# A change to a kernel

A Trainium2 kernel in raw Bass. Each change is traced through the code before it is run; then its result is given, and at the end why.

## The inputs

From the reference program:

~~~python
D_MODEL = 2048
BATCH = 1
SEQ = 256
DEPTH = 1
N_META = 16
GRID_W = 64
ROW_WIN = 8
COL_WIN = 16
NA_HEAD_DIM = 64
NA_WIDTH = D_MODEL // 2
NA_HEADS = NA_WIDTH // NA_HEAD_DIM
SSM_WIDTH = D_MODEL // 2
SSM_GROUP = 16
SSM_GROUPS = SSM_WIDTH // SSM_GROUP
SSM_STATE = 64
DT_MIN = 1e-3
DT_MAX = 1e-1
D_FF = ((8 * D_MODEL // 3 + 255) // 256) * 256
CONV_W = 3
RMS_EPS = 1e-6
IN_SPLITS = [NA_WIDTH, 2 * NA_WIDTH, 3 * NA_WIDTH, 3 * NA_WIDTH + SSM_WIDTH,
             3 * NA_WIDTH + SSM_WIDTH + D_MODEL]
IN_COLS = 3 * NA_WIDTH + SSM_WIDTH + 2 * D_MODEL
kernel_name = "hybrid_natten_s5_convffn_encoder"
_drawn_inputs = setup_inputs
def setup_inputs(seed: int = 0) -> dict:
    key = jax.random.key(seed)
    ks = jax.random.split(key, 24)
    f32 = jnp.float32
    G, N, C = SSM_GROUPS, SSM_STATE, SSM_GROUP
    def nrm(k, shape, scale):
        return jax.random.normal(k, shape, f32) * scale
    n_idx = jnp.arange(N, dtype=f32)
    lam_re = -0.5 + 0.01 * jax.random.normal(ks[5], (DEPTH, 2, G, N), f32)
    lam_im = math.pi * n_idx + 0.01 * jax.random.normal(ks[6], (DEPTH, 2, G, N), f32)
    log_step = jax.random.uniform(ks[7], (DEPTH, 2, G), f32, math.log(DT_MIN), math.log(DT_MAX))
    b_scale = (2.0 * C) ** -0.5
    c_scale = (2.0 * N) ** -0.5
    return {
        "x": nrm(ks[0], (BATCH, SEQ, D_MODEL), 1.0),
        "meta_tokens": nrm(ks[1], (N_META, D_MODEL), 1.0),
        "norm1_g": 1.0 + nrm(ks[2], (DEPTH, D_MODEL), 0.02),
        "w_in": nrm(ks[3], (DEPTH, D_MODEL, IN_COLS), D_MODEL ** -0.5),
        "na_rpb": nrm(ks[4], (DEPTH, NA_HEADS, 2 * ROW_WIN - 1, 2 * COL_WIN - 1), 0.02),
        "ssm_lam_re": lam_re,
        "ssm_lam_im": lam_im,
        "ssm_log_step": log_step,
        "ssm_b_re": nrm(ks[8], (DEPTH, 2, G, N, C), b_scale),
        "ssm_b_im": nrm(ks[9], (DEPTH, 2, G, N, C), b_scale),
        "ssm_c_re": nrm(ks[10], (DEPTH, 2, G, C, N), c_scale),
        "ssm_c_im": nrm(ks[11], (DEPTH, 2, G, C, N), c_scale),
        "ssm_d": nrm(ks[12], (DEPTH, SSM_WIDTH), 1.0),
        "w_glu": nrm(ks[13], (DEPTH, SSM_WIDTH, SSM_WIDTH), SSM_WIDTH ** -0.5),
        "w_proj_na": nrm(ks[14], (DEPTH, NA_WIDTH, D_MODEL), NA_WIDTH ** -0.5),
        "w_proj_ssm": nrm(ks[15], (DEPTH, SSM_WIDTH, D_MODEL), SSM_WIDTH ** -0.5),
        "w_out": nrm(ks[16], (DEPTH, D_MODEL, D_MODEL), D_MODEL ** -0.5),
        "norm2_g": 1.0 + nrm(ks[17], (DEPTH, D_MODEL), 0.02),
        "w_up": nrm(ks[18], (DEPTH, D_MODEL, 2 * D_FF), D_MODEL ** -0.5),
        "conv_w": nrm(ks[19], (DEPTH, CONV_W, D_FF), CONV_W ** -0.5),
        "conv_b": nrm(ks[20], (DEPTH, D_FF), 0.01),
        "w_down": nrm(ks[21], (DEPTH, D_FF, D_MODEL), D_FF ** -0.5),
        "final_g": 1.0 + nrm(ks[22], (D_MODEL,), 0.02),
    }
def setup_inputs(seed=0):
    import zlib
    import numpy as np
    out = dict(_drawn_inputs(seed))
    spreads = {}
    factors = {'norm1_g': 8.0,
     'na_rpb': 23.808,
     'ssm_lam_re': 64.0,
     'ssm_lam_im': 27.286,
     'ssm_log_step': 25.911,
     'ssm_b_re': 39.76,
     'ssm_b_im': 39.432,
     'ssm_c_re': 39.392,
     'ssm_c_im': 39.568,
     'norm2_g': 3.647,
     'conv_b': 23.946,
     'final_g': 7.971}
    for name, (base, spread) in spreads.items():
        noise = np.random.default_rng([zlib.crc32(name.encode()), seed]).standard_normal(out[name].shape)
        drawn = base * np.exp(spread * noise) if base else spread * noise
        out[name] = __import__('jax').numpy.asarray(drawn.astype(out[name].dtype))
    for name, factor in factors.items():
        out[name] = (out[name] * factor).astype(out[name].dtype)
    return out
~~~

## The kernel

This version passes the check below. Parts that the changes do not touch are left out, as marked.

~~~python
import math
from contextlib import ExitStack
import numpy as np
import concourse.bass as bass
from concourse import mybir
D_MODEL = 2048
SEQ = 256
N_META = 16
GRID_W = 64
ROW_WIN = 8
COL_WIN = 16
DH = 64
HEADS = (D_MODEL // 2) // DH
HALF = D_MODEL // 2
GROUP = 16
GROUPS = HALF // GROUP
STATE = 64
D_FF = ((8 * D_MODEL // 3 + 255) // 256) * 256
EPS = 1e-6
SEED = 4
DIRS = 2
P = 128
L = N_META + SEQ
LIVE = N_META - 2
NL = L - LIVE
KT = D_MODEL // P
KH = HALF // P
FT = D_FF // P
DEPTH = 4
UNIT = 1024
CB = 256
UKT = UNIT // CB
G_SCAN = 6
G_SSM = 2
G_ATT = 2 * KT // 2 - G_SCAN - G_SSM
CHUNK = 4
NCH = L // CHUNK
PAIRS = GROUPS // 2
SCAN_STEPS = 6
WSLOTS = 4
GSLOTS = 4
PB = P // (2 * GROUP)
PPU = PAIRS // (4 * G_SSM)
GRID_ROWS = SEQ // GRID_W
# ... lines 45 to 50 left out
EWIN = GRID_ROWS + QROWS * (SEQ // P - 1)
# ... lines 52 to 56 left out
def encoder_block(nc, x, meta, norm1_g, w_in, rpb, lam_re, lam_im, log_step, b_re, b_im, c_re, c_im,
                  ssm_d, w_glu, w_proj_na, w_proj_ssm, w_out, norm2_g, w_up, conv_w, conv_b, w_down,
                  final_g, out):
    F = mybir.dt.float32
    R = mybir.dt.float32r
    ACT = mybir.ActivationFunctionType
    ALU = mybir.AluOpType
    AX = mybir.AxisListType
    ds = bass.ds
    q_d = nc.dram_tensor("q_scratch", [KH, P, NL], F, kind="Internal").ap()
    k_d = nc.dram_tensor("k_scratch", [KH, P, L], F, kind="Internal").ap()
    v_d = nc.dram_tensor("v_scratch", [L, HALF], F, kind="Internal").ap()
    xT_d = nc.dram_tensor("xT_scratch", [P, KT * L], F, kind="Internal").ap()
    pad_d = nc.dram_tensor("rpb_scratch", [HEADS * DROWS, PADW], F, kind="Internal").ap()
    skew_d = nc.dram_tensor("skew_scratch", [GRID_W, HEADS * DROWS, GRID_W], F, kind="Internal").ap()
    ctx = ExitStack()
    with ctx:
        def sem(name):
            return ctx.enter_context(nc.semaphore(name))
        base = (nc.sbuf_base + 31) // 32 * 32
        cursor = [base]
        def keep(name, shape, dt=F):
            t = nc.alloc_sbuf_tensor_at(name, shape, dt, offset=cursor[0])
            cursor[0] += (int(np.prod(shape[1:])) * 4 + 31) // 32 * 32
            return t
# ... lines 82 to 88 stand in the diff
        vm = nc.alloc_sbuf_tensor_at("v_meta", [N_META, KH, P], F, offset=o_tr)
        o_sq = cursor[0]
        sq = keep("square_ring", [P, 2, L])
        rstd = keep("rstd", [P, L])
        ident = keep("ident", [P, P])
        ones = keep("ones", [P, P])
        gains = keep("gains", [P, 2 * KT])
        cvw = keep("conv_params", [P, 4 * FT])
        mask = keep("col_mask", [P, GRID_W])
        stat = keep("att_stats", [P, 4, 2, 2])
        arena = (cursor[0] + 31) // 32 * 32
        def at(name, off, shape, dt=F):
            assert off % 32 == 0 and arena + off + int(np.prod(shape[1:])) * 4 <= nc.sbuf_usable_end, (name, off)
            return nc.alloc_sbuf_tensor_at(name, shape, dt, offset=arena + off)
        xtok = at("x_tokens", 0, [P, 3, D_MODEL])
        X = at("scan_states", 0, [P, NCH + 1, 2 * DIRS, PAIRS])
        gate_ssm = at("gate_ssm", 0, [P, KT, NL])
        ygh = at("gelu_hi", 16512, [P, KH, NL], R)
        ygl = at("gelu_lo", 16512 + 8256, [P, KH, NL], R)
        o_y = 35328
        yT = at("y_ssm", o_y, [P, KH, L])
        x0T = at("x_feature_major", o_y, [P, KT, L])
        braw = at("b_raw", 24576, [P, 2, DIRS * PAIRS, GROUP])
        o_u = o_y + KH * L * 4
# ... lines 113 to 116 left out
        anh = at("attn_hi", o_u, [P, KH, NL], R)
        anl = at("attn_lo", o_u + 8256, [P, KH, NL], R)
        o_p = o_u + 8704 + 10240
        BB = at("b_bar", o_p, [P, DIRS * PAIRS, 3, GROUP])
# ... lines 121 to 126 left out
        cnat = at("c_rows", o_r, [P, DIRS, KH, 2, STATE])
# ... lines 128 to 132 left out
        btmp = at("b_tmp", 0, [P, 2, UNIT])
        grow = at("gain_rows", o_r + 18976, [2 * KT, P])
        crow = at("conv_rows", o_r + 19488, [2 * FT, 2, P])
# ... lines 136 to 144 left out
        WT = at("w_tr", o_g + 8192, [P, 2, 2 * DIRS, P])
        pwW = at("pow_in", o_r + 21088, [P, DIRS * PAIRS, 2, CHUNK])
        gate_na = at("gate_na", o_g, [P, KT, NL])
        t1v = nc.alloc_sbuf_tensor_at("t1_v", [P, 320], F, offset=o_sq)
        t2v = nc.alloc_sbuf_tensor_at("t2_v", [P, 320], F, offset=o_sq + 1280)
        qm = nc.alloc_sbuf_tensor_at("q_meta", [P, KH, 2], F, offset=o_sq + 2560)
        km = nc.alloc_sbuf_tensor_at("k_meta", [P, KH, N_META], F, offset=o_sq + 2624)
# ... lines 152 to 156 left out
        S = at("scores", o_a + 13472, [P, 2, 2, L])
        PT = at("probs_t", o_a + 17824, [P, 2, 2 * SEQ])
        PT2 = at("probs_t2", o_a + 21920, [N_META, 2, SEQ])
        sm = at("meta_scores", o_r + 5632, [2, 2, KH, N_META])
        smx = nc.alloc_sbuf_tensor_at("meta_stats", [2, 4, HEADS], F, offset=o_tr + 4096)
        ptm = at("meta_probs_t", o_a + 25248, [N_META, 2 * HEADS])
        zh = at("z_hi", o_a, [P, KH, NL], R)
        zl = at("z_lo", o_a + 8256, [P, KH, NL], R)
        gt = at("glu_ring", o_a + 16512, [P, 4, NL])
        mt = at("mix_ring", o_a + 16512 + 4128, [P, 4, NL])
        ah = at("hidden_hi", 0, [P, FT, SEQ], R)
        al = at("hidden_lo", 45056, [P, FT, SEQ], R)
        cv = at("conv_ring", 90112, [P, 2, 2, SEQ])
# ... lines 170 to 179 stand in the diff
        s_gtp = sem("gains_transposed")
        s_gcp = sem("gains_copied")
        s_par = sem("params_loaded")
        s_fg = sem("final_gain_loaded")
        s_raw = [sem(f"unit_loaded_{i}") for i in range(DEPTH)]
        s_hi = sem("unit_hi_made")
        s_lo = sem("unit_split")
        s_used = sem("unit_consumed")
        s_const = sem("constants_made")
        s_xtp = sem("x_transposed")
        s_xt = sem("xT_copied")
# ... lines 191 to 257 left out
        s_gs = sem("gate_sigmoid_made")
        s_sg = sem("glu_gate_made")
        s_z = sem("z_made")
        s_zh = sem("z_hi_made")
        s_zl = sem("z_lo_made")
        s_mx = sem("mix_made")
        s_mh = sem("mix_hi_made")
        s_ml = sem("mix_lo_made")
        s_h1 = sem("h1_block_added")
        s_c = sem("conv_started")
        s_cd = sem("conv_made")
        s_ge = sem("hidden_gelu_made")
# ... lines 270 to 279 stand in the diff
        block = ctx.enter_context(nc.Block())
        U_U, U_V, U_K, U_Q, U_G = 0, 16, 32, 48, 64
        U_GLU = U_G + 64
        U_PROJ = U_GLU + 8
        U_OUT = U_PROJ + 32
        U_UP = U_OUT + 32
        U_DOWN = U_UP + 4 * FT
        U_END = U_DOWN + 2 * FT
        ITERS_IN = 2
        def kblock(w, col, kq):
            return w[kq * UKT * P:(kq + 1) * UKT * P, ds(col, CB)].rearrange("(t p) c -> p t c", p=P)
        def slot(ring, k):
            return ring[:, k % DEPTH, :]
        @block.sync
        def _(sp):
            for h in range(2):
                cs = slice(h * HALF, (h + 1) * HALF)
                sp.dma_start(xtok[0:N_META, 0, cs], meta[:, cs]).then_inc(s_x[h], 16)
                sp.dma_start(xtok[N_META:P, 0, cs], x[0, 0:P - N_META, cs]).then_inc(s_x[h], 16)
                sp.dma_start(xtok[:, 1, cs], x[0, P - N_META:2 * P - N_META, cs]).then_inc(s_x[h], 16)
                sp.dma_start(xtok[0:N_META, 2, cs], x[0, 2 * P - N_META:SEQ, cs]).then_inc(s_x[h], 16)
            def load(base_u, k, src):
                if isinstance(base_u, int) and base_u + k < DEPTH:
                    pass
                else:
                    sp.wait_ge(s_lo, base_u + (k - DEPTH + 1))
                dst = slot(raw, k)
                if len(src.shape) == 3:
                    dst = dst.rearrange("p (t c) -> p t c", t=src.shape[1])
                sp.dma_start(dst, src).then_inc(s_raw[k % DEPTH], 16)
            def load_in(first, col0, i, units=range(8)):
                for k in units:
                    load(first + 8 * i, k, kblock(w_in[0], i * (2 * CB) + (col0 + (k // 4) * CB), k % 4))
            load_in(U_U, 3 * HALF, 0, range(DEPTH))
            sp.wait_ge(s_xt, KT)
            sp.dma_start(xT_d, x0T[:, :, :].rearrange("p k t -> p (k t)")).then_inc(s_spill, 16)
            load_in(U_U, 3 * HALF, 0, range(DEPTH, 8))
            with sp.Fori(1, ITERS_IN) as i:
                load_in(U_U, 3 * HALF, i)
            with sp.Fori(0, ITERS_IN) as i:
                load_in(U_V, 2 * HALF, i)
            sp.wait_ge(s_pad2, 16)
            with sp.Fori(0, ITERS_IN) as i:
                for k in range(8):
                    load_in(U_K, HALF, i, (k,))
                    for n in range(GRID_W // (8 * ITERS_IN)):
                        c = i * (GRID_W // ITERS_IN) + (k * (GRID_W // (8 * ITERS_IN)) + n)
                        sp.dma_start(skew_d[ds(c, 1), :, :].rearrange("a r w -> (a r) w"),
                                     pad_d[:, ds((GRID_W - 1) - c, GRID_W)]).then_inc(s_pad3, 16)
            with sp.Fori(0, ITERS_IN) as i:
                load_in(U_Q, 0, i)
            with sp.Fori(0, 8) as i:
                load_in(U_G, 4 * HALF, i)
            for k in range(8):
                load(U_GLU, k, kblock(w_glu[0], (k // 2) * CB, k % 2))
            with sp.Fori(0, 4) as i:
                for k in range(8):
                    w = (w_proj_na, w_proj_ssm)[k % 4 // 2]
                    load(U_PROJ + 8 * i, k, kblock(w[0], i * (2 * CB) + (k // 4) * CB, k % 2))
            with sp.Fori(0, 4) as i:
                for k in range(8):
                    load(U_OUT + 8 * i, k, kblock(w_out[0], i * (2 * CB) + (k // 4) * CB, k % 4))
            with sp.Fori(0, FT // 4) as i:
# ... lines 343 to 352 stand in the diff
            sp.wait_ge(s_out, 32)
        def hi_unit(act, base_u, k):
            act.wait_ge(s_raw[k % DEPTH], base_u * 4 + 16 * (k // DEPTH + 1))
            if not (isinstance(base_u, int) and base_u + k < DEPTH):
                act.wait_ge(s_used, base_u + (k - DEPTH + 1))
            act.activation(slot(whi, k), slot(raw, k), ACT.Copy).then_inc(s_hi, 1)
        def lo_unit(pool, base_u, k):
            pool.wait_ge(s_hi, base_u + (k + 1))
            pool.tensor_tensor(slot(wlo, k), slot(raw, k), slot(whi, k).bitcast(F), ALU.subtract).then_inc(s_lo, 1)
        def split_loop(eng, unit, first, iters, per):
            with eng.Fori(0, iters) as i:
                for k in range(per):
                    unit(eng, (first + DEPTH) + per * i, k)
        def norm_lo(pool, which, n):
            with pool.Fori(0, KT // DEPTH) as i:
                for k in range(DEPTH):
                    pool.wait_ge(s_nh, DEPTH * i + (KT * which + k + 1))
                    pool.tensor_tensor(hnl[:, ds(DEPTH * i + k, 1), 0:n].rearrange("p k n -> p (k n)"), tr[:, k, 0:n],
                                       hnh[:, ds(DEPTH * i + k, 1), 0:n].rearrange("p k n -> p (k n)").bitcast(F),
                                       ALU.subtract).then_inc(s_nl, 1)
        def matrices(eng, dst, powers, tab, first, second, pair, sl, d, t1, t2):
# ... lines 374 to 378 left out
            for o, part, at_slot in ((a, 0, first), (b, 1, second)):
                for r in range(2):
                    eng.tensor_tensor(o[:, :, r, :, :], powers[:, dq, part, :].unsqueeze(3).to_broadcast(full),
                                      tab[:, dq, at_slot + r, :].unsqueeze(2).to_broadcast(full), ALU.mult)
            eng.drain()
            for h in range(2):
                hs = slice(64 * h, 64 * h + 64)
                o = dst[hs, sl:sl + 2, d, :, :].rearrange("p q r (n g c) -> p q r n g c", g=2, c=GROUP)[:, :, :, :, h, :]
                last = eng.tensor_tensor(o, a[hs], b[hs], ALU.add)
# ... lines 388 to 392 left out
        def y_copy(copy, eng, p, i, k, half, done):
            eng.wait_ge(s_yps, p + (k + 1 + SEED))
            b = k % PB
            for j in range(half * CHUNK // 2, (half + 1) * CHUNK // 2):
# ... lines 397 to 400 left out
        def _(pool):
            pool.sem_inc(s_nl, SEED)
            pool.memset(ones[:, :], 1.0).then_inc(s_const, 1)
            pool.memset(ident[:, :], 0.0)
# ... lines 405 to 407 left out
            pool.affine_select(out=ident[:, :], in_=ident[:, :], compare_op=ALU.not_equal, fill=1.0,
# ... lines 409 to 451 left out
            pool.wait_ge(s_lo, U_Q + DEPTH)
# ... lines 453 to 473 left out
            pool.wait_ge(s_lo, U_G + 4 * (G_SCAN + G_SSM) + DEPTH)
# ... lines 475 to 492 left out
        def _(act):
            for seeded in (s_ptsb, s_g, s_ge, s_u, s_kev, s_vtd, s_vcp, s_wts, s_tm, s_ysa):
                act.sem_inc(seeded, SEED)
            for n, g in enumerate((norm1_g[0], norm2_g[0])):
                act.dma_start(grow[n * KT:(n + 1) * KT, :], g.rearrange("(k p) -> k p", p=P)).then_inc(s_gain, 16)
            def squares(src, tile, t, ring, k, lo, n):
                act.wait_ge(s_sq_used, t + (SEED - ring.shape[1]))
                act.activation(ring[:, k, 0:n], src[:, ds(tile, 1), lo:lo + n].rearrange("p k n -> p (k n)"),
                               ACT.Square).then_inc(s_sq, 1)
# ... lines 502 to 504 left out
            def norm_hi(which, n):
                with act.Fori(0, KT // DEPTH) as i:
                    for k in range(DEPTH):
                        act.wait_ge(s_nt, DEPTH * i + (KT * which + k + 1))
# ... lines 509 to 531 left out
            act.dma_start(crow[FT:2 * FT, 1, :], conv_b[0].rearrange("(k p) -> k p", p=P)).then_inc(s_par, 16)
# ... lines 533 to 536 left out
            for r, c in enumerate((c_re, c_im)):
                for d in range(DIRS):
                    act.dma_start(cnat[:, d, :, r, :],
                                  c[0, d].rearrange("(k g) c n -> (g c) k n", k=KH)).then_inc(s_par, 16)
            act.wait_ge(s_spill, 16)
            with act.Fori(0, ITERS_IN) as i:
                for k in range(2):
                    for n in range(4):
                        hi_unit(act, (U_U + DEPTH) + 8 * i, 4 * k + n)
                    act.wait_ge(s_used, 8 * i + (U_U + 4 * (k + 1)))
                    for m in range(2):
                        for b in range(PB):
                            for j in range(CHUNK):
                                src = ps[32 * b:32 * b + 32, 2 * k + m, 0:L].rearrange("p (c j) -> p j c", j=CHUNK)
# ... lines 551 to 562 left out
            for d in range(DIRS):
                for q in range(2):
                    n = 2 * d + q
                    act.wait_ge(s_ctp, n + 1)
                    for h in range(2):
                        hs = slice(64 * h, 64 * h + 64)
                        for sl, part, sign in ((0, 0, 1.0), (1, 1, -1.0), (2, 0, -1.0)):
                            src = ps[64 * part:64 * part + 64, 4 + n, :].rearrange("p (q g c) -> p q g c", g=2, c=GROUP)
# ... lines 571 to 573 left out
            def v_copy(i, k, start):
# ... lines 575 to 580 left out
                act.activation(vm[:, ds(4 * i + 2 * k, 2), :].rearrange("p a b -> p (a b)"),
                               ps[0:N_META, b, 0:CB], ACT.Copy).then_inc(s_vcp, 1)
# ... lines 583 to 586 left out
                act.dma_start(v_d[2 * P:L, ds(col, CB)], vst[0:N_META, 2, :]).then_inc(s_vst, 16)
            def v_blocks(i, start):
                for k in range(2):
                    for n in range(4):
                        hi_unit(act, (U_V + DEPTH) + 8 * i, 4 * k + n)
                    act.wait_ge(s_used, 8 * i + (U_V + 4 * (k + 1)))
# ... lines 593 to 612 left out
            def k_blocks(i, start):
                for k in range(8):
# ... lines 615 to 617 left out
                    if k % 4 == 3:
                        act.wait_ge(s_used, 8 * i + (U_K + k + 1))
# ... lines 620 to 626 left out
            with act.Fori(0, ITERS_IN) as i:
                for k in range(2):
                    for n in range(4):
                        hi_unit(act, (U_Q + DEPTH) + 8 * i, 4 * k + n)
                    act.wait_ge(s_used, 8 * i + (U_Q + 4 * (k + 1)))
                    act.wait_ge(s_kst, 64 * i + 128)
                    store_block(i, k, NL, 4, q_d, qm, 2)
            def gate_block(gate, f, base_u, used, banks):
                act.wait_ge(s_used, base_u + used)
# ... lines 636 to 643 left out
            def b_copy(p, k):
                for h in range(2):
                    hs = slice(64 * h, 64 * h + 64)
                    src = BB[hs, :, 1:3, :].rearrange("p (d q) r c -> p d q r c", d=DIRS)[:, :, ds(p + k, 1), :, :]
# ... lines 648 to 678 left out
            def att_load(b, j):
# ... lines 680 to 683 left out
                act.dma_start(vs[0:N_META, j, 2, :], v_d[2 * P:L, ds(b * P, P)]).then_inc(s_qkv[j], 16)
# ... lines 685 to 701 left out
            def att_hi(i, j):
                act.wait_ge(s_pv, 4 * i + (2 * (j + 1) + SEED))
                act.activation(anh[:, ds(2 * i + j, 1), 2:NL].rearrange("p k n -> p (k n)"),
                               ps[:, 5, 0:SEQ], ACT.Copy).then_inc(s_ah, 1)
# ... lines 706 to 735 left out
            act.activation(ptm[:, :], ps[0:N_META, 2, 0:2 * HEADS], ACT.Copy).then_inc(s_m6, 1)
            for q in range(2):
                for n in range(4):
                    hi_unit(act, U_GLU + DEPTH, 4 * q + n)
                    if 4 * q + n == 1:
                        act.wait_ge(s_m7, 1)
                        act.activation(anh[:, :, 0:2], ps[:, 3, 0:2 * KH].rearrange("p (b t) -> p b t", t=2), ACT.Copy)\
                           .then_inc(s_m8, 1)
                    if q:
                        gate = (gate_na, gate_ssm)[n % 2][:, KT // 2 * (n // 2):KT // 2 * (n // 2 + 1), :]
                        act.activation(gate, gate, ACT.Sigmoid).then_inc(s_gs, 1)
                act.wait_ge(s_used, U_GLU + 4 * (q + 1))
# ... lines 748 to 764 left out
            act.wait_ge(s_mx, KT + SEED)
            act.dma_start(xT[:, :, :].rearrange("p k t -> p (k t)"), xT_d).then_inc(s_xre, 16)
            with act.Fori(0, 4) as i:
                for k in range(2):
# ... lines 769 to 771 left out
                    for m in range(2):
                        tile = 4 * i + (2 * k + m)
                        squares(xT, tile, tile + (KT + 1), sq, m, LIVE, NL)
# ... lines 775 to 777 left out
            with act.Fori(0, FT // 4) as i:
                for k in range(2):
                    for n in range(4):
                        hi_unit(act, (U_UP + DEPTH) + 16 * i, 8 * k + n)
                    act.wait_ge(s_used, 16 * i + (U_UP + 8 * k + 4))
                    if k == 0:
                        act.wait_ge(s_ge, 4 * i + SEED)
                    for m in range(2):
                        f = 4 * i + (2 * k + m)
                        act.activation(cv[:, k, m, :], ps[:, 4 * k + m, 2:NL], ACT.Identity,
                                       scale=cvw[:, ds(f + FT, 1)], bias=cvw[:, ds(f + 3 * FT, 1)]).then_inc(s_c, 1)
                    for n in range(4, 8):
                        hi_unit(act, (U_UP + DEPTH) + 16 * i, 8 * k + n)
                    if k == 0:
                        act.wait_ge(s_fl, 4 * i + SEED)
                    for m in range(2):
                        act.wait_ge(s_cd, 4 * i + (2 * k + m + 1))
                        act.activation(ge[:, k, m, :], cv[:, k, m, :], ACT.Gelu_apprx_tanh).then_inc(s_ge, 1)
                    for m in range(2):
                        act.wait_ge(s_fm, 4 * i + (2 * k + m + 1) + SEED)
                        act.activation(ah[:, ds(4 * i + (2 * k + m), 1), :].rearrange("p k n -> p (k n)"),
                                       ge[:, k, m, :], ACT.Copy).then_inc(s_fh, 1)
            act.wait_ge(s_fl, FT + SEED)
# ... lines 801 to 810 stand in the diff
            act.activation(otok[:, 1, :], otok[:, 1, :], ACT.Copy, scale=fin[:, 1, 7:8]).then_inc(s_oc1, 1)
        @block.vector
        def _(dve):
            for seeded in (s_nm, s_al, s_mx, s_h1, s_fm, s_fl, s_ssb, s_ysb):
                dve.sem_inc(seeded, SEED)
            for k in range(KT):
                dve.wait_ge(s_xtp, k + 1)
                dve.tensor_copy(x0T[:, k, :], ps[:, k % 4, 0:L]).then_inc(s_xt, 1)
            def norm(which, lo, n):
                dve.wait_ge(s_ss, which + 1)
                dve.tensor_scalar(rstd[:, 0:n], ps[:, 6, 0:n], 1.0 / D_MODEL, EPS, ALU.mult, ALU.add).then_inc(s_var, 1)
                if which == 0:
                    dve.wait_ge(s_gtp, 1)
                    dve.tensor_copy(gains[:, :], ps[:, 7, 0:2 * KT]).then_inc(s_gcp, 1)
                dve.wait_ge(s_sd, which + 1)
                dve.reciprocal(rstd[:, 0:n], rstd[:, 0:n])
                dve.drain()
                src = xT if which else x0T
                if which < 2:
                    with dve.Fori(0, KT // DEPTH) as i:
                        for k in range(DEPTH):
                            dve.wait_ge(s_nl, DEPTH * i + (KT * which + SEED))
                            dve.scalar_tensor_tensor(
                                out=tr[:, k, 0:n], in0=src[:, ds(DEPTH * i + k, 1), lo:lo + n].rearrange("p k n -> p (k n)"),
                                scalar=gains[:, ds(DEPTH * i + (KT * which + k), 1)], in1=rstd[:, 0:n],
                                op0=ALU.mult, op1=ALU.mult).then_inc(s_nt, 1)
# ... lines 837 to 841 left out
            dve.tensor_copy(cvw[:, :], ps[:, 7, 48:48 + 4 * FT])
# ... lines 843 to 845 left out
            dve.tensor_tensor(dD[0:2 * GROUP, :, :], ident[0:2 * GROUP, 0:2 * GROUP].unsqueeze(1).to_broadcast(full),
                              ps[0:2 * GROUP, 7, 416:448].unsqueeze(2).to_broadcast(full), ALU.mult)
# ... lines 848 to 850 left out
            def mul(o, a, b):
                dve.tensor_tensor(o, a, b, ALU.mult)
            def cmul(o, a, b, t):
# ... lines 854 to 859 left out
                dve.tensor_tensor(o[1], t[2], t[3], ALU.add)
# ... lines 861 to 865 left out
            dve.tensor_scalar(v(10), v(5), 1.0 / (2 * math.pi), ROUND, ALU.mult, ALU.add).then_inc(s_pcp, 1)
            dve.drain()
            dve.tensor_scalar(v(10), v(10), ROUND, None, ALU.subtract)
            for c in (TWO_PI_HI, TWO_PI_MID, TWO_PI_LO):
                dve.drain()
                dve.scalar_tensor_tensor(out=v(5), in0=v(10), scalar=-c, in1=v(5), op0=ALU.mult, op1=ALU.add)
# ... lines 872 to 936 left out
            dve.nop().then_inc(s_pd, 1)
# ... lines 938 to 942 left out
            def s_copy(p, k):
                dve.wait_ge(s_sps, p + (k + 1 + SEED))
                dst = X[:, 1:NCH + 1, :, ds(p + k, 1)].rearrange("p c r q -> p (r q) c")
                src = ps[:, 6 + k % 2, 0:4 * NCH].rearrange("p (r c) -> p r c", c=NCH)
                dve.tensor_copy(dst[:, 0:2, :], src[:, 0:2, :])
                dve.tensor_copy(dst[:, 2:4, :], src[:, 2:4, ::-1]).then_inc(s_ssb, 1)
# ... lines 949 to 958 left out
            dve.wait_ge(s_lo, U_K + DEPTH)
# ... lines 960 to 982 left out
            dve.nop().then_inc(s_scan, 1)
# ... lines 984 to 1014 left out
            dve.wait_ge(s_lo, U_G + DEPTH + 4 * G_SCAN)
# ... lines 1016 to 1018 left out
            def att_scores(i, k):
# ... lines 1020 to 1032 left out
                dve.tensor_scalar(stat[:, k, 0, :], stat[:, k, 0, :], -1.0, None, ALU.mult).then_inc(s_nm, 1)
# ... lines 1034 to 1046 left out
            def att_iteration(i, start):
                for k in range(4):
                    att_scores(i, k)
                    if start and k == 0:
                        dve.wait_ge(s_ysa, PAIRS + SEED)
                        dve.wait_ge(s_ygh, 1)
                        dve.tensor_tensor(ygl[:, :, :], yT[:, :, LIVE:L], ygh[:, :, :].bitcast(F), ALU.subtract).then_inc(s_ygl, 1)
# ... lines 1054 to 1061 left out
            dve.tensor_tensor(anl[:, :, 0:2], ps[:, 3, 0:2 * KH].rearrange("p (b t) -> p b t", t=2),
                              anh[:, :, 0:2].bitcast(F), ALU.subtract).then_inc(s_mal, 1)
            for n in range(KH):
# ... lines 1065 to 1067 left out
                dve.tensor_tensor(mt[:, n % 4, :], yT[:, n, LIVE:L], gt[:, n % 4, :], ALU.mult).then_inc(s_z, 1)
                if n % 4 == 3:
                    for m in range(n - 3, n + 1):
                        dve.wait_ge(s_zh, m + 1)
                        dve.tensor_tensor(zl[:, m, :], mt[:, m % 4, :], zh[:, m, :].bitcast(F), ALU.subtract).then_inc(s_zl, 1)
            dve.wait_ge(s_gs, 4)
            dve.wait_ge(s_zl, KH)
            with dve.Fori(0, 4) as i:
                for k in range(2):
                    dve.wait_ge(s_used, 8 * i + (U_PROJ + 4 * (k + 1)))
                    for m in range(2):
                        f = 4 * i + (2 * k + m)
                        dve.tensor_tensor(mt[:, 2 * k + m, :], ps[:, 4 * k + m, 0:NL],
                                          gate_na[:, ds(f, 1), :].rearrange("p k n -> p (k n)"), ALU.mult)
                        dve.tensor_tensor(gt[:, 2 * k + m, :], ps[:, 4 * k + 2 + m, 0:NL],
                                          gate_ssm[:, ds(f, 1), :].rearrange("p k n -> p (k n)"), ALU.mult)
                    dve.drain()
                    for m in range(2):
                        dve.tensor_tensor(mt[:, 2 * k + m, :], mt[:, 2 * k + m, :], gt[:, 2 * k + m, :], ALU.add).then_inc(s_mx, 1)
                    for m in range(2):
                        f = 4 * i + (2 * k + m)
                        dve.wait_ge(s_mh, f + 1)
                        dve.tensor_tensor(hnl[:, ds(f, 1), 0:NL].rearrange("p k n -> p (k n)"), mt[:, 2 * k + m, :],
                                          hnh[:, ds(f, 1), 0:NL].rearrange("p k n -> p (k n)").bitcast(F),
                                          ALU.subtract).then_inc(s_ml, 1)
            dve.wait_ge(s_xre, 16)
            with dve.Fori(0, 4) as i:
                for k in range(2):
                    dve.wait_ge(s_used, 8 * i + (U_OUT + 4 * (k + 1)))
                    for m in range(2):
                        h = xT[:, ds(4 * i + (2 * k + m), 1), LIVE:L].rearrange("p k n -> p (k n)")
                        last = dve.tensor_tensor(h, h, ps[:, 2 * k + m, 0:NL], ALU.add)
                    last.then_inc(s_h1, 1)
            norm(1, LIVE, NL)
            with dve.Fori(0, FT // 4) as i:
                for k in range(2):
                    for m in range(2):
# ... lines 1105 to 1107 left out
                        dve.scalar_tensor_tensor(out=c, in0=ps[:, 4 * k + m, 1:NL - 1], scalar=cvw[:, ds(f, 1)], in1=c,
                                                 op0=ALU.mult, op1=ALU.add)
                        dve.drain()
                        dve.scalar_tensor_tensor(out=cv[:, k, m, 0:SEQ - 1], in0=ps[:, 4 * k + m, 3:NL],
                                                 scalar=cvw[:, ds(f + 2 * FT, 1)], in1=cv[:, k, m, 0:SEQ - 1],
                                                 op0=ALU.mult, op1=ALU.add).then_inc(s_cd, 1)
                    dve.wait_ge(s_used, 16 * i + (U_UP + 8 * (k + 1)))
                    for m in range(2):
                        dve.wait_ge(s_ge, 4 * i + (2 * k + m + 1) + SEED)
                        dve.tensor_tensor(ge[:, k, m, :], ge[:, k, m, :], ps[:, 4 * k + 2 + m, 0:SEQ], ALU.mult)\
                           .then_inc(s_fm, 1)
                    for m in range(2):
                        f = 4 * i + (2 * k + m)
                        dve.wait_ge(s_fh, f + 1)
# ... lines 1122 to 1145 stand in the diff
            for seeded in (s_pv, s_sq_used, s_vtp, s_ptps, s_wtp, s_sps, s_yps):
                pe.sem_inc(seeded, SEED)
            mm = nc.tensor.matmul
            def half_unit(base_u, k, q, units, m, xh, xl, lo, n, bank):
                if m == 0:
                    pe.wait_ge(s_lo, base_u + (k + 1))
                for t in range(UKT):
                    kt = q * UKT + t
                    cols = slice(t * CB + m * P, t * CB + (m + 1) * P)
                    o = ps[:, bank, 0:n]
                    mm(o, slot(whi, k)[:, cols], xh[:, kt, lo:lo + n], start=kt == 0, stop=False)
                    mm(o, slot(whi, k)[:, cols], xl[:, kt, lo:lo + n], start=False, stop=False)
                    ins = mm(o, slot(wlo, k)[:, cols], xh[:, kt, lo:lo + n], start=False, stop=kt == units * UKT - 1)
                if m == 1:
                    ins.then_inc(s_used, 1)
            def product(base_u, k0, units, xh, xl, lo, n, banks, split_before=None, split=s_nl):
                for q in range(units):
                    if split_before is not None:
                        pe.wait_ge(split, split_before + UKT * (q + 1))
                    for m in range(2):
                        half_unit(base_u, k0 + q, q, units, m, xh, xl, lo, n, banks[m])
            pe.wait_ge(s_const, 2)
            for k in range(KT):
                if k % KH == 0:
                    pe.wait_ge(s_x[k // KH], 64)
                if k >= 4:
                    pe.wait_ge(s_xt, k - 3)
                cs = slice(k * P, (k + 1) * P)
                nc.tensor.transpose(ps[:, k % 4, 0:P], xtok[:, 0, cs], ident[:, :])
                nc.tensor.transpose(ps[:, k % 4, P:2 * P], xtok[:, 1, cs], ident[:, :])
                nc.tensor.transpose(ps[:, k % 4, 2 * P:L], xtok[0:N_META, 2, cs], ident[0:N_META, 0:N_META]).then_inc(s_xtp, 1)
            def norm_sum(t, first, last, ring, k, n):
                pe.wait_ge(s_sq, t)
                mm(ps[:, 6, 0:n], ones[:, :], ring[:, k, 0:n], start=first, stop=last).then_inc(s_sq_used, 1)
            def norm_summed(which):
                pe.wait_ge(s_sq_used, KT * (which + 1) + SEED)
                pe.nop().then_inc(s_ss, 1)
            for k in range(KT):
                norm_sum(k + 1, k == 0, k == KT - 1, tr, k % DEPTH, L)
            norm_summed(0)
            pe.wait_ge(s_gain, 32)
            nc.tensor.transpose(ps[:, 7, 0:2 * KT], grow[:, :], ident[0:2 * KT, 0:2 * KT]).then_inc(s_gtp, 1)
# ... lines 1188 to 1194 left out
            for n in range(2):
                nc.tensor.transpose(ps[:, 7, 48 + 88 * n:48 + 88 * (n + 1)], crow[:, n, :], ident[0:88, 0:88])
            for n in range(3):
                nc.tensor.transpose(ps[:, 7, 224 + 64 * n:224 + 64 * (n + 1)], rows[:, n, :], ident[0:64, 0:64])
            nc.tensor.transpose(ps[0:2 * GROUP, 7, 416:448], drow[:, :], ident[0:32, 0:32])\
              .then_inc(s_ptp, 1)
            for n in range(4):
# ... lines 1202 to 1204 left out
                for b in range(4):
                    ins = nc.tensor.transpose(ps[:, 4 + n, b * P:(b + 1) * P],
                                              cnat[:, d, 4 * q + b, :, :].rearrange("p r n -> p (r n)"), ident[:, :])
                ins.then_inc(s_ctp, 1)
            pe.wait_ge(s_u, 4 + SEED)
            def v_transposes(i, k):
# ... lines 1211 to 1214 left out
                for m in range(2):
# ... lines 1216 to 1218 left out
                    ins = nc.tensor.transpose(ps[0:N_META, b + 1, m * P:(m + 1) * P],
                                              stg[:, k % 2, m, 2 * P:L], ident[:, :])
                ins.then_inc(s_vtp, 1)
# ... lines 1222 to 1231 left out
            def w_trans(p, k):
# ... lines 1233 to 1236 left out
                for d in range(DIRS):
                    for r in range(2):
                        n = 2 * d + r
                        ins = nc.tensor.transpose(ps[:, 4 + k % 2, n * P:(n + 1) * P], Wn[:, k % WSLOTS, d, r, :], ident[:, :])
                ins.then_inc(s_wtp, 1)
            def chunk_in(p, k):
                pe.wait_ge(s_wts, p + (k + 1 + SEED))
                pe.wait_ge(s_ssb, p + (k - 1 + SEED))
                for n in range(2 * DIRS):
                    u = U[:, ds(p + k, 1), :].rearrange("p a c -> p (a c)")
                    ins = mm(ps[:, 6 + k % 2, n * NCH:(n + 1) * NCH], WT[:, k % 2, n, :], u, start=True, stop=True)
                ins.then_inc(s_sps, 1)
# ... lines 1249 to 1268 left out
            def kernel(p, k):
# ... lines 1270 to 1284 left out
                for r in range(2):
                    ins = mm(o(CHUNK, 2 * CHUNK - 1), bm(0, r), g(0, r, 1, CHUNK), start=r == 0, stop=r == 1)
                ins.then_inc(s_kps, 1)
            def chunk_out(p, k):
# ... lines 1289 to 1293 left out
                for n in range(2 * DIRS):
# ... lines 1295 to 1297 left out
                    ins = mm(o[:, ::-1] if d else o, Gn[:, k % GSLOTS, d, r, a:a + P], st, start=False, stop=n == 3)
                ins.then_inc(s_yps, 1)
            pe.wait_ge(s_ssb, PAIRS + SEED)
            pe.wait_ge(s_g, G_SCAN + SEED)
            for h in range(HEADS):
                b, hh = h // 2, h % 2
                hs = slice(DH * hh, DH * (hh + 1))
                ins = mm(ps[0:2, 2 + hh, b * N_META:(b + 1) * N_META], qm[hs, b, :], km[hs, b, :], start=True, stop=True)
            ins.then_inc(s_m1, 1)
# ... lines 1307 to 1320 left out
            def scores(i, k):
# ... lines 1322 to 1327 left out
                for t in range(2):
                    ins = mm(ps[:, 2 * hh + t, 0:L], qs[hs, j, 2 + t * P:2 + (t + 1) * P], ks[hs, j, :], start=True, stop=True)
                ins.then_inc(s_qk, 1)
            def probs_t(i, k):
                pe.wait_ge(s_p, 4 * i + (k + 1))
                pe.wait_ge(s_ptsb, 4 * i + (k + SEED))
                for t in range(2):
# ... lines 1335 to 1337 left out
                    ins = nc.tensor.transpose(ps[0:N_META, 2 * (k % 2) + t, L:L + P], S[:, k % 2, t, 2 * P:L], ident[:, :])
                ins.then_inc(s_ptps, 1)
            def values(i, k):
# ... lines 1341 to 1348 left out
                mm(o, vs[0:N_META, j % 2, 2, hs], PT2[:, k % 2, :], start=False, stop=True).then_inc(s_pv, 1)
            def att_iteration(i, start):
                for k in range(4):
                    base_u = U_G + 4 * (G_SCAN + G_SSM) + 8 * i
                    first = start and k == 0
                    if not first:
# ... lines 1355 to 1357 left out
                    for q in range(2):
                        for m in range(2):
                            half_unit(base_u, 2 * k + q, 2 * (k % 2) + q, 4, m, hnh, hnl, LIVE, NL, 6 + m)
                        if q == 0 and first:
# ... lines 1362 to 1371 left out
            for h in range(HEADS):
                b, hh = h // 2, h % 2
                ins = nc.tensor.transpose(ps[0:N_META, 2, 2 * h:2 * h + 2], sm[:, hh, b, :], ident[0:2, 0:2])
            ins.then_inc(s_m5, 1)
# ... lines 1376 to 1379 left out
            for h in range(HEADS):
                b, hh = h // 2, h % 2
                hs = slice(DH * hh, DH * (hh + 1))
                ins = mm(ps[hs, 3, 2 * b:2 * b + 2], vm[:, b, hs], ptm[:, 2 * h:2 * h + 2], start=True, stop=True)
            ins.then_inc(s_m7, 1)
            pe.wait_ge(s_mal, 1)
            pe.wait_ge(s_al, KH + SEED)
            for k in range(1, 4):
                product(U_GLU, 2 * k, 2, ygh, ygl, 0, NL, (2 * k, 2 * k + 1))
            with pe.Fori(0, 4) as i:
                for k in range(2):
                    pe.wait_ge(s_mx, 4 * i + (2 * k - 2 + SEED))
                    product(U_PROJ + 8 * i, 4 * k, 2, anh, anl, 0, NL, (4 * k, 4 * k + 1))
                    pe.wait_ge(s_zl, KH)
                    product(U_PROJ + 8 * i, 4 * k + 2, 2, zh, zl, 0, NL, (4 * k + 2, 4 * k + 3))
            def out_blocks(i, start):
                for k in range(2):
                    pe.wait_ge(s_h1, 2 * i + (k - 1 + SEED))
                    product(U_OUT + 8 * i, 4 * k, 4, hnh, hnl, 0, NL, (2 * k, 2 * k + 1), 0, s_ml)
                    for m in range(2):
                        if k or not start:
                            norm_sum(4 * i + (KT + 2 * k + m - 1), start and m == 0, False, sq, m, NL)
            out_blocks(0, True)
            with pe.Fori(1, 4) as i:
                out_blocks(i, False)
            for m in range(2):
                norm_sum(2 * KT + m - 1, False, m == 1, sq, m, NL)
            norm_summed(1)
            with pe.Fori(0, FT // 4) as i:
                for k in range(2):
# ... lines 1410 to 1443 stand in the diff
def kernel(**inputs):
    import numpy as _np
    import concourse.bacc as _bacc
    from concourse import mybir as _mybir
    from concourse.bass_utils import run_bass_kernel_spmd as _run
    nc = _bacc.Bacc("TRN2", target_bir_lowering=False, num_devices=1)
    arrays, args = {}, []
    for name in _INS:
        a = _np.ascontiguousarray(inputs[name])
        arrays[f"in_{name}"] = a
        args.append(nc.dram_tensor(f"in_{name}", a.shape, _mybir.dt.from_np(a.dtype), kind="ExternalInput").ap())
    args.append(nc.dram_tensor("out_h", (1, SEQ, D_MODEL), _mybir.dt.float32, kind="ExternalOutput").ap())
# ... lines 1456 to 1458 left out
~~~

## The check

Each version is built for the chip and then run in the instruction-level simulator with its race detector on. The run must end, and the outputs must be finite and agree with the reference within bounds. A version can fail by a data race, a semaphore race, a deadlock, NaN or inf, wrong values, a read of memory that it has not written, or a refusal by the build. The simulator fills memory that was never written with NaN and refuses most reads of bytes that still belong to an earlier tile.

## Change 1, to the kernel above

~~~diff
--- before.py
+++ after.py
@@ -82,7 +82,9 @@
         raw = keep("w_raw", [P, DEPTH, UNIT])
         whi = keep("w_hi", [P, DEPTH, UNIT], R)
         wlo = keep("w_lo", [P, DEPTH, UNIT], R)
+        o_hnh = cursor[0]
         hnh = keep("act_hi", [P, KT, L], R)
+        o_hnl = cursor[0]
         hnl = keep("act_lo", [P, KT, L], R)
         o_tr = cursor[0]
         tr = keep("norm_ring", [P, DEPTH, L])
@@ -170,10 +172,10 @@
         ge = at("gelu_ring", 94208, [P, 2, 2, SEQ])
         o_x = 98304
         xT = at("xT", o_x, [P, KT, L])
-        otok = at("out_tokens", 0, [P, SEQ // P, D_MODEL])
+        otok = nc.alloc_sbuf_tensor_at("out_tokens", [P, SEQ // P, D_MODEL], F, offset=o_hnh)
         grep = at("final_gain", 90112, [P, D_MODEL])
-        sqt = at("token_squares", 16384, [P, 2, 512])
-        fin = at("final_stats", 20480, [P, 2, KT // 2])
+        sqt = nc.alloc_sbuf_tensor_at("token_squares", [P, 2, 512], F, offset=o_hnl)
+        fin = nc.alloc_sbuf_tensor_at("final_stats", [P, 2, 8], F, offset=o_hnl + 4096)
         ps = ctx.enter_context(nc.psum_tensor("ps", [P, 8, 512], F))
         s_x = [sem(f"x_loaded_{h}") for h in range(2)]
         s_gain = sem("gains_loaded")
@@ -270,10 +272,10 @@
         s_fm = sem("hidden_made")
         s_fh = sem("hidden_hi_made")
         s_fl = sem("hidden_lo_made")
-        s_h2 = sem("h2_made")
-        s_ot = sem("out_transposed")
-        s_oc = sem("out_copied")
-        s_oc1 = sem("out_half_made")
+        s_dn = sem("token_sums_done")
+        s_og = sem("out_gained")
+        s_oc = sem("out_scaled")
+        s_oc1 = sem("out_scaled_by_act")
         s_sum = sem("token_squares_summed")
         s_rs = sem("final_scale_made")
         s_out = sem("out_stored")
@@ -343,10 +345,11 @@
                 for k in range(16):
                     col = i * (2 * CB) + ((k // 8) * CB + (k % 8 // 4) * D_FF)
                     load(U_UP + 16 * i, k, kblock(w_up[0], col, k % 4))
-            with sp.Fori(0, FT // 2) as i:
-                for k in range(4):
-                    src = w_down[0][ds(i * (2 * P) + (k // 2) * P, P), (k % 2) * UNIT:(k % 2 + 1) * UNIT]
-                    load(U_DOWN + 4 * i, k, src)
+            for half in range(2):
+                with sp.Fori(0, FT // 4) as i:
+                    for k in range(4):
+                        src = w_down[0][ds(i * (4 * P) + k * P, P), half * UNIT:(half + 1) * UNIT]
+                        load(U_DOWN + half * FT + 4 * i, k, src)
             for n in range(SEQ // P):
                 sp.wait_ge((s_oc, s_oc1)[n], 1)
                 sp.dma_start(out[0, n * P:(n + 1) * P, :], otok[:, n, :]).then_inc(s_out, 16)
@@ -801,10 +804,14 @@
             act.dma_start(grep[:, :], final_g.rearrange("(a n) -> a n", a=1).to_broadcast([P, D_MODEL])).then_inc(s_fg, 16)
             split_loop(act, hi_unit, U_DOWN, FT // 2 - 1, 4)
             root_table()
-            for n in range(KT // 2):
-                act.wait_ge(s_ot, n + 1)
-                act.activation(sqt[:, n % 2, :], ps[:, n, :], ACT.Square, accum_out=fin[:, 0, n:n + 1]).then_inc(s_sum, 1)
-                act.drain()
+            for half in range(2):
+                for t in range(2):
+                    act.wait_ge(s_dn, 1 if half == 0 else 2 + t)
+                    for c in range(2):
+                        n = 4 * half + 2 * t + c
+                        act.activation(sqt[:, c, :], ps[:, n, :], ACT.Square,
+                                       accum_out=fin[:, 0, 4 * t + 2 * half + c:4 * t + 2 * half + c + 1]).then_inc(s_sum, 1)
+                    act.drain()
             act.wait_ge(s_var, 3)
             act.activation(fin[:, 1, 4:6], fin[:, 1, 2:4], ACT.Sqrt).then_inc(s_sd, 1)
             act.wait_ge(s_rs, 1)
@@ -1122,24 +1129,22 @@
                         dve.tensor_tensor(al[:, ds(f, 1), :].rearrange("p k n -> p (k n)"), ge[:, k, m, :],
                                           ah[:, ds(f, 1), :].rearrange("p k n -> p (k n)").bitcast(F),
                                           ALU.subtract).then_inc(s_fl, 1)
-            for m in range(0, KT, 2):
-                dve.wait_ge(s_used, U_END - 1 if m < KH else U_END)
-                h = xT[:, m:m + 2, N_META:L]
-                dve.tensor_tensor(h, h, ps[:, m // 2, :].rearrange("p (a b) -> p a b", a=2), ALU.add).then_inc(s_h2, 1)
             dve.wait_ge(s_fg, 16)
-            for n in range(KT // 2):
-                dve.wait_ge(s_ot, n + 1)
-                dve.wait_ge(s_sum, n + 1)
-                g, t = n // 2, n % 2
-                dve.tensor_tensor(otok[:, t, 512 * g:512 * (g + 1)], ps[:, n, :], grep[:, 512 * g:512 * (g + 1)],
-                                  ALU.mult)
-            dve.drain()
-            dve.reduce_sum(fin[:, 1, 0:2], fin[:, 0, :].rearrange("p (g t) -> p t g", t=2), AX.X)
+            for half in range(2):
+                for t in range(2):
+                    dve.wait_ge(s_dn, 1 if half == 0 else 2 + t)
+                    for c in range(2):
+                        cols = slice(half * UNIT + 512 * c, half * UNIT + 512 * (c + 1))
+                        dve.tensor_tensor(otok[:, t, cols], ps[:, 4 * half + 2 * t + c, :], grep[:, cols], ALU.mult)\
+                           .then_inc(s_og, 1)
+            dve.wait_ge(s_sum, 8)
+            dve.reduce_sum(fin[:, 1, 0:2], fin[:, 0, :].rearrange("p (t g) -> p t g", t=2), AX.X)
             dve.drain()
             dve.tensor_scalar(fin[:, 1, 2:4], fin[:, 1, 0:2], 1.0 / D_MODEL, EPS, ALU.mult, ALU.add).then_inc(s_var, 1)
             dve.wait_ge(s_sd, 3)
-            dve.reciprocal(fin[:, 1, 6:8], fin[:, 1, 4:6]).then_inc(s_rs, 1)
-            dve.drain()
+            dve.reciprocal(fin[:, 1, 6:8], fin[:, 1, 4:6])
+            dve.drain()
+            dve.nop().then_inc(s_rs, 1)
             dve.tensor_scalar(otok[:, 0, :], otok[:, 0, :], fin[:, 1, 6:7], None, ALU.mult).then_inc(s_oc, 1)
         @block.tensor
         def _(pe):
@@ -1410,34 +1415,44 @@
                     pe.wait_ge(s_fm, 4 * i + (2 * k - 2 + SEED))
                     product(U_UP + 16 * i, 8 * k, 4, hnh, hnl, 0, NL, (4 * k, 4 * k + 1), KT + SEED)
                     product(U_UP + 16 * i, 8 * k + 4, 4, hnh, hnl, 2, SEQ, (4 * k + 2, 4 * k + 3))
-            def down(base_u, kt, k, first, final):
-                pe.wait_ge(s_lo, base_u + (k + 1))
-                pe.wait_ge(s_fl, kt + (1 + SEED))
-                xh = ah[:, kt, :] if isinstance(kt, int) else ah[:, ds(kt, 1), :].rearrange("p k n -> p (k n)")
-                xl = al[:, kt, :] if isinstance(kt, int) else al[:, ds(kt, 1), :].rearrange("p k n -> p (k n)")
-                for m in range(8):
-                    g = 8 * (k % 2) + m
-                    o = ps[:, g // 2, (g % 2) * SEQ:(g % 2 + 1) * SEQ]
-                    cols = slice(m * P, (m + 1) * P)
-                    mm(o, slot(whi, k)[:, cols], xh, start=first and g % 2 == 0, stop=False, skip_group_check=True)
-                    mm(o, slot(whi, k)[:, cols], xl, start=False, stop=False, skip_group_check=True)
-                    ins = mm(o, slot(wlo, k)[:, cols], xh, start=False, stop=final, skip_group_check=True)
-                ins.then_inc(s_used, 1)
+            def residual(half):
+                for t in range(2):
+                    for c in range(2):
+                        for j in range(4):
+                            mm(ps[:, 4 * half + 2 * t + c, j * P:(j + 1) * P],
+                               xT[:, KH * half + 4 * c + j, N_META + t * P:N_META + (t + 1) * P], ident[:, :],
+                               start=j == 0, stop=False, skip_group_check=True)
+            def down(half, kt):
+                n = half * FT + kt
+                k = n % DEPTH
+                pe.wait_ge(s_lo, U_DOWN + n + 1)
+                if half == 0:
+                    pe.wait_ge(s_fl, kt + 1 + SEED)
+                for t in range(2):
+                    ts = slice(t * P, (t + 1) * P)
+                    for c in range(2):
+                        o = ps[:, 4 * half + 2 * t + c, :]
+                        cols = slice(512 * c, 512 * (c + 1))
+                        mm(o, ah[:, kt, ts], slot(whi, k)[:, cols], start=False, stop=False, skip_group_check=True)
+                        mm(o, al[:, kt, ts], slot(whi, k)[:, cols], start=False, stop=False, skip_group_check=True)
+                        ins = mm(o, ah[:, kt, ts], slot(wlo, k)[:, cols], start=False, stop=kt == FT - 1,
+                                 skip_group_check=True)
+                    if half and kt == FT - 1:
+                        ins.then_inc(s_dn, 1)
+                if half and kt == FT - 1:
+                    pass
+                else:
+                    ins.then_inc(s_used, 1)
+            pe.wait_ge(s_fm, FT - 2 + SEED)
+            residual(0)
+            for kt in range(FT):
+                down(0, kt)
+            pe.wait_ge(s_used, U_DOWN + FT)
+            pe.nop().then_inc(s_dn, 1)
             pe.wait_ge(s_fm, FT + SEED)
-            for k in range(4):
-                down(U_DOWN, k // 2, k, k < 2, False)
-            with pe.Fori(1, FT // 2 - 1) as i:
-                for k in range(4):
-                    down(U_DOWN + 4 * i, 2 * i + k // 2, k, False, False)
-            for k in range(4):
-                down(U_END - 4, FT - 2 + k // 2, k, False, k >= 2)
-            for n in range(KT // 2):
-                g, t = n // 2, n % 2
-                pe.wait_ge(s_h2, max(2 * g + 2, n + 1))
-                for k in range(4):
-                    ins = nc.tensor.transpose(ps[:, n, k * P:(k + 1) * P],
-                                              xT[:, 4 * g + k, N_META + t * P:N_META + (t + 1) * P], ident[:, :])
-                ins.then_inc(s_ot, 1)
+            residual(1)
+            for kt in range(FT):
+                down(1, kt)
 _INS = ["x", "meta_tokens", "norm1_g", "w_in", "na_rpb", "ssm_lam_re", "ssm_lam_im", "ssm_log_step", "ssm_b_re",
         "ssm_b_im", "ssm_c_re", "ssm_c_im", "ssm_d", "w_glu", "w_proj_na", "w_proj_ssm", "w_out", "norm2_g",
         "w_up", "conv_w", "conv_b", "w_down", "final_g"]
~~~

### Trace

1. Hunks in order.
 - `o_hnh` and `o_hnl` record the offsets of `hnh` and `hnl`.
 - `otok` moves onto `hnh`; `sqt` and `fin` move onto `hnl`.
 - Semaphores `s_h2` and `s_ot` go; `s_dn` and `s_og` come; `s_oc` and `s_oc1` are renamed only.
 - The `w_down` loads run as two column halves, 44 units each.
 - ACT squares banks 0 to 7 on `s_dn`.
 - DVE loses the residual add and the `s_ot` and `s_sum` waits per bank; it waits `s_dn`, increments `s_og`, and waits `s_sum` 8 once.
 - PE adds the residual by identity matmul, then runs `down(half, kt)` with tokens as output rows.

2. Could the moved buffers overrun or hit live bytes? `otok` needs 2*2048*4 = 16384 bytes per partition against 16*272*4 = 17408 in `hnh`. `sqt` takes 4096 bytes at `o_hnl`, and `fin` takes 64 from 4096, inside `hnl`. The last readers of `hnh` and `hnl` are the up products on PE. The first writers of the new names wait `s_dn >= 1`, which follows `pe.wait_ge(s_used, U_DOWN + FT)`. All up products complete before that. Closed.

3. Do loads match uses? FT = 5632/128 = 44. Load index is `U_DOWN + half * FT + 4 * i`, with slot k. First trip: rows 0 to 511 into slots 0 to 3. Last trip i = 10: rows 5120 to 5631. Half 1 starts at unit 44, and 44 % 4 = 0, so `k = n % DEPTH` names the same slot. ACT's `split_loop(..., U_DOWN, FT // 2 - 1, 4)` covers units 4 to 87; the up loop's look-ahead makes units 0 to 3. Totals stay 88.

4. Can a missing `s_used` increment hang anything? Unit 87 alone skips it, leaving `U_END - 1`. The highest ACT wait is for unit 87: `s_used >= U_DOWN + 84`. The DVE wait for `U_END` is removed. No hang there.

5. Does the residual land properly? Bank 4*half+2t+c, columns j*128, takes `xT` tile 8*half+4c+j, tokens 16+128t onward. With `xT` as lhsT and `ident` as rhs, the result is token by feature. Only j = 0 has start, which clears the bank's bits; the PSUM page of the Trainium skill says a matmul without it overwrites where bits are clear, so j = 1 to 3 overwrite and the down products add. Each down output is one 512-column bank. Operands `ah`, `al`, `whi`, `wlo` are all float32r in SBUF. Values are right.

6. Are banks 0 to 3 free for `residual(0)`? The last up trip i = 10, k = 0 uses them. Its DVE products bring `s_fm` to 42 + SEED, and PE waits `FT - 2 + SEED` = 46. The DVE reads of banks 0 and 1 lead through `s_cd` and `s_ge` to those products. Banks 4 to 7 wait for 48. `xT` was finished by DVE before norm 1, so it is ordered too. For half 0, `s_fl >= kt + 1 + SEED` guards `ah` and `al`; half 1 inherits the final value 48. Closed.

7. `s_dn` runs as follows: the nop gives 1, unit 87 with t = 0 gives 2, with t = 1 gives 3. All come from PE in order. The nop is preceded by a wait on matmul-attached increments, so it does signal completion. Meanwhile PE writes banks 4 to 7 during half 0 reading, and banks 6 and 7 while 4 and 5 are read. There is no overlap with PE.

8. Are the two readers kept apart? Old DVE code had `dve.wait_ge(s_sum, n + 1)` before reading `ps[:, n, :]`, so ACT's Square of that bank had completed. New DVE waits only `dve.wait_ge(s_dn, 1 if half == 0 else 2 + t)`, and ACT waits the same values. Both then read `ps[:, 4 * half + 2 * t + c, :]` over all 128 partitions in the same c order. `s_og` is incremented, but no printed line waits on it. `s_sum >= 8` comes only after all DVE bank reads. Nothing orders the pair.

9. Does timing separate them? In half 0 it likely does: ACT must first finish unit 87's hi copy, which needs `s_used >= U_DOWN + 84`, while DVE reads banks 0 to 3 at `s_dn` = 1. In half 1, ACT has the last units of PE time to finish banks 0 to 3, so it can well be waiting at `s_dn >= 2` beside DVE. Both then start bank 4 on the same increment; bank 6 repeats this at 3. The PSUM page states that a ScalarE read with a VectorE read of one bank and quadrant raises PSUM_COLLISION, reads against reads included.

10. Could the rest of the tail fail? `fin[:, 0]` index 4t+2*half+c matches `"p (t g) -> p t g"`. The reduce waits all eight sums. The reciprocal is drained before the nop raises `s_rs`, and that drain also completes the DVE `otok` writes which ACT then scales. `sqt` is rewritten only by ACT, with a drain between. `grep` at 90112 is loaded after `s_fl` is full, once `cv` and `ge` are done. These close.

11. Weighing: values, counts and lifetimes all hold. The one remaining fault is the same-bank reading by ACT and DVE in banks 0 to 7, unordered on every schedule and probably simultaneous at banks 4 and 6. The remaining doubt is whether the race detector counts two reads as a bank conflict. The forecast is a conflict reported at these reads.

Verdict before the run: it fails with a data race (chance of passing: 22 in 100).

### Result

The version failed with a data race.

~~~text
PsumBankConflict: PSUM bank conflict (core 0): Activation READ(ps) and the earlier DVE READ(ps) both use PSUM bank 0, partitions 0-31, and nothing orders them: the earlier instruction is DVE instruction #1152 and engine Activation is only synchronized with DVE instructions through #1151.
Prior Instruction I-6392 : DVE TensorTensor wait:S[token_sums_done]>=1 out=[dt.float32@out_tokens_127_set:[[4096, 128], [1, 512]]] in=[dt.float32@ps_set:[[4096, 128], [1, 512]], dt.float32@final_gain_128_set:[[2048, 128], [1, 512]]] op=AluOpType.mult  update:S[out_gained]++1
Current Instruction I-4760 : ACT Activation wait:S[token_sums_done]>=1 out=[dt.float32@token_squares_129_set:[[1024, 128], [1, 512]], dt.float32@final_stats_130_set:[[16, 128], [1, 1]]] in=[dt.float32@ps_set:[[4096, 128], [1, 512]], 0, 1, 0] func=ActivationFunctionType.Square  update:S[token_squares_summed]++1
~~~

## Trying a fix

Step 8 found this fault. Activation's Square I-4760 and the DVE multiply I-6392, instruction #1152, both wait only for `token_sums_done` at 1 and read bank 0; Activation has synchronized only through #1151. A wait on `s_og` before each Square orders all eight banks.

~~~diff
--- before.py
+++ after.py
@@ -810,4 +810,5 @@
                     for c in range(2):
                         n = 4 * half + 2 * t + c
+                        act.wait_ge(s_og, n + 1)
                         act.activation(sqt[:, c, :], ps[:, n, :], ACT.Square,
                                        accum_out=fin[:, 0, 4 * t + 2 * half + c:4 * t + 2 * half + c + 1]).then_inc(s_sum, 1)
~~~

DVE multiplies banks 0 to 7 in order and raises `s_og` to n + 1 after reading bank n, so each Square follows its bank's DVE read. DVE waits `s_sum` only after all eight increments, so the new waits form no cycle. No buffer or semaphore is added. The remaining risk is a second fault in the moved output buffers, the residual products or the left-out lines that the first message hid. Chance of passing: 88 in 100.

The patched version passed the check.

The passing run confirms that the eight `s_og` waits order the bank reads and that no second fault reported by the check lay behind the first; the patched version was not run on a chip. This cures the fault. It gives up only the freedom of ACT's Square to run before or beside DVE's read of the same bank, so the squares now also follow DVE's `s_fg` wait. No printed line shows another place to mend.

## Why change 1 failed

The rule comes from the Trainium skill's PSUM page: two engines on one bank and quadrant collide, a ScalarE read with a VectorE read included. A shared wait on PE orders neither reader after the other. The starting kernel was protected by `dve.wait_ge(s_sum, n + 1)` before each bank's DVE read, which the change removed. On a chip an overlap ends in status 1004, with readers mostly getting wrong data. Overlap is likely at banks 4 and 6 and less so at bank 0; not run.

The trace in hindsight. The forecast before the change was run was right. Step 8 decided it and holds: it set the removed `s_sum` wait beside the new `s_dn` wait and saw that `s_og` has no printed waiter. Step 9's timing is an estimate that no run shows. It expected half 0 to be apart in time, since ACT first needs `s_used >= U_DOWN + 84` while DVE starts after 44 units; the checker asks for an ordering and reported bank 0 all the same. The doubt left in step 11, whether two reads count as a bank conflict, is settled by the message. Step 6's chain for the conv reads of banks 0 and 1 stands in printed lines: the reads before `s_cd`, ACT's wait on it, and DVE's wait on `s_ge`. The first message confirms none of the closed steps; the patched version keeps the layout and PE code that they cover, and it passed.

To carry over. When a change makes ScalarE and VectorE wait for one TensorE signal before reading the same quadrant of the same PSUM bank, look for an ordering between the two reads, such as a wait of one reader on an increment that follows the other's read; a shared producer wait does not order them, and reads against reads collide too.
